# A change to a kernel

A Trainium2 kernel in raw Bass. Each change is traced through the code before it is run; then its result is given, and at the end why.

## The inputs

From the reference program:

~~~python
D_MODEL = 1024
BATCH = 1
SEQ = 512
DEPTH = 2
GRID_W = 64
CTX_LEN = 256
EXPAND = 2
D_INNER = EXPAND * D_MODEL
HG_HEAD_DIM = 128
HG_HEADS = D_INNER // HG_HEAD_DIM
HG_STREAMS = 5
FT_GROUPS = 8
FT_GROUP_DIM = D_INNER // FT_GROUPS
CHUNK = 64
N_MIXERS = 2
N_HGRN = (DEPTH + 1) // 2
N_FOURIER = DEPTH // 2
EPS = 1e-6
DEPTH_2 = 1
N_META = 16
D_RNN = 1024
N_RNN_HEADS = 4
RNN_HEAD_DIM = D_RNN // N_RNN_HEADS
RNN_CONV_WIDTH = 4
RG_LRU_C = 8.0
D_CONV = 1024
CONV_WIDTH = 31
D_FF = 2816
FFN_RESIDUAL_WEIGHT = 0.5
IN_SIZES = (D_RNN, D_RNN, D_CONV, D_CONV, D_MODEL, D_MODEL)
IN_TOTAL = sum(IN_SIZES)
IN_SPLITS = tuple(int(v) for v in np.cumsum(IN_SIZES)[:-1])
_drawn_inputs = setup_inputs
def setup_inputs(seed=0):
    out = dict(first_inputs(seed))
    for name, value in second_inputs(seed + 1).items():
        if name != "x":
            out[name + "_2"] = value
    return out
def setup_inputs(seed=0):
    import zlib
    import numpy as np
    out = dict(_drawn_inputs(seed))
    spreads = {}
    factors = {'ctx': 7.924,
     'c_ctx': 8.0,
     'ada_b': 4.779,
     'norm_g': 3.14,
     'hg_lb_logits': 6.511,
     'hg_norm_g': 4.358,
     'ffn1_norm_2': 6.461,
     'mix_norm_2': 6.388,
     'b_in_2': 9.824,
     'rnn_conv_b_2': 12.127,
     'rg_b_a_2': 61.123,
     'rg_b_x_2': 49.451,
     'conv_dw_b_2': 64.0,
     'conv_ln_g_2': 61.368,
     'conv_ln_b_2': 200.0,
     'conv_b_proj_2': 200.0,
     'ffn2_norm_2': 21.987,
     'final_norm_2': 21.067}
    for name, (base, spread) in spreads.items():
        noise = np.random.default_rng([zlib.crc32(name.encode()), seed]).standard_normal(out[name].shape)
        drawn = base * np.exp(spread * noise) if base else spread * noise
        out[name] = __import__('jax').numpy.asarray(drawn.astype(out[name].dtype))
    for name, factor in factors.items():
        out[name] = (out[name] * factor).astype(out[name].dtype)
    return out
~~~

## The kernel

This version passes the check below. Parts that the changes do not touch are left out, as marked.

~~~python
from contextlib import ExitStack
import numpy as np
import concourse.bass as bass
from concourse import mybir
F32 = mybir.dt.float32
F32R = mybir.dt.float32r
I32 = mybir.dt.int32
ALU = mybir.AluOpType
ACT = mybir.ActivationFunctionType
ds = bass.ds
P = 128
D = 1024
KD = D // P
E = 2048
HEADS = E // P
T = 512
TT = T // P
TC = 256
# ... lines 19 to 23 left out
TM = META + T
# ... lines 25 to 34 left out
_sizes = [("c", 2 * KD), ("ada_b0", 16), ("gate_b", 16), ("ada_b1", 16), ("norm_g0", KD), ("norm_g1", KD),
          ("lb", 2 * 2 * HEADS), ("hg_g", 1), ("final_g", KD), ("ffn1_g", KD), ("mix_g", KD),
          ("b_in", 48), ("rw", RW * KD), ("rb", KD), ("b_a", KD), ("b_x", KD), ("lam", KD),
          ("dw", DW * KD), ("dwb", KD), ("ln_g", KD), ("ln_b", KD), ("cpb", KD), ("ffn2_g", KD),
          ("out_g", KD)]
VEC = {}
_at = 0
for _n, _s in _sizes:
# ... lines 43 to 49 stand in the diff
        self.eng, self.sem, self.base, self.i, self.per, self.n = eng, sem, 0, 0, 0, 0
    def mark(self, instruction):
        instruction.then_inc(self.sem, 1)
        self.n += 1
    def wait(self):
        self.eng.wait_ge(self.sem, self.i * self.per + self.base + self.n)
    def link(self, instruction):
        self.mark(instruction)
        self.wait()
    def enter(self, i, per):
        self.base += self.n
        self.n, self.i, self.per = 0, i, per
    def leave(self, trips):
        assert self.n == self.per, f"{self.sem.name}: {self.n} signals an iteration, not {self.per}"
        self.base += trips * self.per
        self.n, self.i, self.per = 0, 0, 0
# ... lines 66 to 68 left out
    def take(self, name, shape, dt=F32):
        size = int(np.prod(shape[1:])) * 4
        tensor = self.nc.alloc_sbuf_tensor_at(name, shape, dt, offset=self.at)
        self.at += (size + 31) // 32 * 32
        return tensor
# ... lines 74 to 77 left out
def program(nc, wts, ada_in, gate_in, x_in, ctx_in, meta_in, vec_in, mask_in, ident_in, dft_in, chan_in, out):
    nblocks = wts.shape[0]
    with ExitStack() as top:
        def sem(name):
            return top.enter_context(nc.semaphore(name))
        g = Region(nc, (nc.sbuf_base + 63) // 64 * 64)
        w_raw = g.take("w_raw", [P, 2, BLK])
        w_hi = g.take("w_hi", [P, 2, BLK], F32R)
        w_lo = g.take("w_lo", [P, 2, BLK], F32R)
        vec = g.take("vec", [P, NVEC])
        ones_d = g.take("ones_d", [P, P])
        ones_h = g.take("ones_h", [P, P])
# ... lines 90 to 95 stand in the diff
        scale = g.take("scale", [P, 3, KD])
        csil = g.take("csil", [P, KD, 2])
        c_hi = g.take("c_hi", [P, KD, 2], F32R)
        c_lo = g.take("c_lo", [P, KD, 2], F32R)
        lbt = g.take("lbt", [P, 6, 2 * HEADS])
# ... lines 101 to 147 left out
        n2 = {k: b.take(f"n2_{k}", [P, 2 if k == "tmp" else 1, TM]) for k in ("sum", "sq", "tmp")}
        n_hi, n_lo = b.take("n_hi", [P, KD, TM], F32R), b.take("n_lo", [P, KD, TM], F32R)
# ... lines 150 to 154 left out
        a_hi, a_lo = m.take("a_hi", [P, KD, T], F32R), m.take("a_lo", [P, KD, T], F32R)
        gate = m.take("gate", [P, 2, KD, T])
        mk = m.over()
        cv = mk.take("cv", [P, KD, T])
        gvs, ggs = mk.take("gvs", [P, TM]), mk.take("ggs", [P, TM])
        vpad = mk.take("vpad", [P, DW - 1 + TM])
        xpad = mk.take("xpad", [P, 2, RW - 1 + TM + 1])
        xr = mk.take("xr", [P, 2, TM])
# ... lines 163 to 172 stand in the diff
        w_loaded = [sem(f"w_loaded{s}") for s in range(2)]
        hi_ready = [sem(f"hi_ready{s}") for s in range(2)]
        lo_ready = [sem(f"lo_ready{s}") for s in range(2)]
        w_used = [sem(f"w_used{s}") for s in range(2)]
        phase_over = sem("phase_over")
        vec_in_s, x_in_s, xc_in_s, const_in_s, dft_in_s, chan_in_s, x1_in_s, meta_in_s, out_s = [
            sem(n) for n in ("vec_loaded", "x_loaded", "ctx_loaded", "const_loaded", "dft_loaded",
                             "chan_loaded", "x1_loaded", "meta_loaded", "out_stored")]
        ident_in_s = sem("ident_loaded")
        ADA_LOADS = [(ada_raw[0][:, 0:3], 0, 3), (ada_raw[0][:, 3:6], 3, 6), (ada_raw[1][:, 0:3], 6, 9),
                     (ada_raw[1][:, 3:6], 9, 12), (ada_raw[1][:, 6:8], 12, 14), (ada_raw[1][:, 8:10], 14, 16)]
        ada_loaded = [sem(f"ada_loaded{n}") for n in range(len(ADA_LOADS))]
        gate_loaded, gate_used = sem("gate_loaded"), sem("gate_used")
        consts_set = sem("consts_set")
        small = {e: sem(f"small_{e}") for e in ("act", "dve")}
        own_s = {e: sem(f"own_{e}") for e in ("act", "dve")}
        ada_done = sem("ada_done")
        acc_free = sem("acc_free")
        pe_scan, act_scan, dve_scan = sem("pe_scan"), sem("act_scan"), sem("dve_scan")
        PE_SCAN, ACT_SCAN, DVE_SCAN = 18, 7, 11
        gates_ready = sem("gates_ready")
        y_ready, y_hi_ready = sem("y_ready"), sem("y_hi_ready")
        z_taken = sem("z_taken")
        def residual_sems(tag):
            return {k: sem(f"{tag}_{k}") for k in ("res", "sq", "add")}
        def norm_sems(tag):
            return {k: sem(f"{tag}_{k}") for k in ("sum", "mean", "root", "tmp", "hi", "lo")}
        N0, N0C, N1, NFIN, NF1, NMIX, NF2, NOUT = [
            norm_sems(t) for t in ("n0", "n0c", "n1", "nfin", "nf1", "nmix", "nf2", "nout")]
        R0, R0C, RC, RF, RA, RD1, RM, RD2 = [
# ... lines 203 to 214 stand in the diff
            return t[:, j] if isinstance(j, int) else t[:, ds(j, 1)].rearrange("p a n -> p (a n)")
        def rate(j):
            return rgc[:, 6:8].rearrange("p a k -> p (a k)")[:, ds(j, 1)]
        class Stream:
            def __init__(self):
                self.base, self.i, self.per = 0, 0, 0
            def enter(self, i, per):
                self.i, self.per = i, per
            def leave(self, trips):
                self.base += trips * self.per
                self.i = self.per = 0
            def slot(self, k):
                return k % 2, self.i * (self.per // 2) + (self.base // 2 + k // 2)
            def wait_done(self, eng, k):
                s, use = self.slot(k)
                eng.wait_ge(w_used[s], use + 2)
        block = top.enter_context(nc.Block())
        @block.sync
        def _(sp):
# ... lines 234 to 243 left out
        def _(pool):
# ... lines 245 to 251 left out
            pool.wait_ge(w_used[1], 3 * HEADS + 1)
# ... lines 253 to 258 left out
            pool.wait_ge(NOUT["lo"], KD)
# ... lines 260 to 262 left out
        def _(pe):
            st = Stream()
            over = [0]
            def phase_end():
                over[0] += 1
                pe.drain().then_inc(phase_over, 1)
                pe.wait_ge(phase_over, 3 * over[0])
# ... lines 270 to 275 left out
            def take(k):
                s, use = st.slot(k)
                pe.wait_ge(lo_ready[s], use + 2)
                return s
            def tiles(s, outs, xs, ks, start, stop, first=0):
                for n, k in enumerate(ks):
                    c = slice((first + n) * P, (first + n + 1) * P)
                    last = three(outs, w_hi[:, s, c], w_lo[:, s, c], *xs(k),
                                 start=start and n == 0, stop=stop and n == len(ks) - 1)
                return last
            def whole(hi, lo, a=0, b=T):
                return lambda k: ([hi[:, k, a:b]], [lo[:, k, a:b]])
# ... lines 288 to 321 left out
            def as_cut(N, xs):
                def of(k):
                    pe.wait_ge(N["lo"], k + 1)
                    return xs(k)
                return of
            def pe_head(i, j):
                def free(k):
                    pe.wait_ge(acc_free, i * 6 + (k + 1))
                def project(k, part):
# ... lines 331 to 333 left out
                    if part == "a":
                        s = take(k)
                        free(k)
                        xs = whole(h_hi, h_lo)
                        tiles(s, [ps[:, a]], as_cut(N0, xs) if j is None and k == 0 else xs, range(4), True, False)
                    elif part == "b":
                        xs = whole(h_hi, h_lo)
# ... lines 341 to 344 left out
                    elif part == "c":
                        xs = whole(hc_hi, hc_lo, 0, TC)
# ... lines 347 to 359 left out
                def dve(n):
                    pe.wait_ge(dve_scan, j * DVE_SCAN + n)
# ... lines 362 to 424 left out
                def norm():
# ... lines 426 to 434 left out
                project(4, "b"); output(); project(5, "ada"); norm()
            st.enter(0, 6)
            pe_head(0, None)
            st.leave(1)
            with pe.Fori(0, HEADS - 1) as j:
                st.enter(j, 6)
                pe_head(j + 1, j)
            st.leave(HEADS - 1)
# ... lines 443 to 449 stand in the diff
                        o = bank2(2 * a) if n == TM else [ps[:, 2 * a]]
# ... lines 451 to 457 stand in the diff
            residual(RC, KD // 2, 2, whole(y_hi, y_lo), T)
            mean(N1, T, n1["sum"][:, 0])
            pe.wait_ge(N1["lo"], KD)
            pe.wait_ge(dft_split["dve"], 2)
            phase_end()
            def pe_group(i, j):
                def project(k):
# ... lines 465 to 468 left out
                    tiles(s, [ps[:, k % 2]], whole(g_hi, g_lo), range(8), True, True).then_inc(w_used[s], 1)
# ... lines 470 to 507 left out
            residual(RF, KD // 2, 2, whole(y_hi, y_lo), T)
            mean(NFIN, T, n1["sum"][:, 0])
            phase_end()
            mean(NF1, TM, n2["sum"][:, 0])
            def feed_forward(tags, N, last_tag, n):
                inner = halved(n_hi, n_lo) if n == TM else whole(n_hi, n_lo, META, TM)
# ... lines 514 to 529 stand in the diff
            feed_forward(("f1a", "f1b", "f1c"), NF1, RD1, TM)
            mean(NMIX, TM, n2["sum"][:, 0])
            pe.wait_ge(NMIX["lo"], KD)
            phase_end()
            with pe.Fori(0, KD // 2) as i:
                st.enter(i, 14)
                for k in range(12):
                    s = take(k)
                    pe.wait_ge(mx_acc, i * 14 + (k + 1 if k else 2))
                    if k < 6:
                        tiles(s, bank2(2 * (k % 2)), halved(n_hi, n_lo), range(KD), True, True
                              ).then_inc(w_used[s], 1)
                    else:
                        tiles(s, [ps[:, 2 * (k % 2)]], whole(n_hi, n_lo, META, TM), range(KD), True, True
                              ).then_inc(w_used[s], 1)
                for k in (12, 13):
                    s = take(k)
                    if k == 12:
                        pe.wait_ge(mx_dve, i * 12 + 4)
                    pe.wait_ge(mx_acc, i * 14 + (k + 1))
                    for m_ in range(2):
                        last = tiles(s, bank2((4 if k == 12 else 0) + 2 * m_), halved(xr_hi, xr_lo),
# ... lines 552 to 574 stand in the diff
            mean(NOUT, T, n2["sum"][:, 0])
        @block.scalar
        def _(act):
            st = Stream()
            over = [0]
            own = Own(act, own_s["act"])
            run = nc.scalar.activation
            def phase_end():
                over[0] += 1
                act.drain().then_inc(phase_over, 1)
                act.wait_ge(phase_over, 3 * over[0])
            def cut(k):
                s, use = st.slot(k)
                act.wait_ge(w_loaded[s], use * 16 + 16)
                act.wait_ge(w_used[s], use + 1)
                run(w_hi[:, s], w_raw[:, s], ACT.Copy).then_inc(hi_ready[s], 1)
            def after(k):
                st.wait_done(act, k)
                cut(k + 2)
            def root(N, acc, rt_):
                act.wait_ge(N["mean"], 1)
                run(rt_, acc, ACT.Sqrt, bias=eps[:]).then_inc(N["root"], 1)
            def norm_hi(N, hi, tmp, shift):
                for k in range(KD):
                    act.wait_ge(N["tmp"], k + 1)
                    run(hi(k), tmp(k), ACT.Identity, bias=shift(k)).then_inc(N["hi"], 1)
            def squares(R, src, sq):
                for k in range(KD):
                    if k:
                        act.wait_ge(R["add"], k)
                    run(sq, src(k), ACT.Square).then_inc(R["sq"], 1)
            def square_one(R, m_, src, sq, credit):
                act.wait_ge(R["res"], m_ + (1 + credit))
                act.wait_ge(R["add"], m_ + 2)
                run(sq, src, ACT.Square).then_inc(R["sq"], 1)
# ... lines 610 to 617 stand in the diff
            act.wait_ge(small["act"], 1)
            run(c_hi[:], csil[:], ACT.Copy).then_inc(small["act"], 1)
            act.wait_ge(consts_set, 2)
            run(lbt[:, 1:3], lbt[:, 1:3], ACT.Exp).then_inc(small["act"], 1)
            act.wait_ge(consts_set, 3)
            run(rgc[:, 1], rgc[:, 0], ACT.Exp, scale=-1.0).then_inc(small["act"], 1)
# ... lines 624 to 635 left out
            def act_head(i, j, f):
                def pe(n):
                    act.wait_ge(pe_scan, j * PE_SCAN + n)
                def dve(n):
                    act.wait_ge(dve_scan, j * DVE_SCAN + n)
                def stage(k):
# ... lines 642 to 645 left out
                    if k == 0:
                        if j is not None:
                            pe(2)
                        run(q_st[:], a, ACT.Silu).then_inc(acc_free, 1)
# ... lines 650 to 654 left out
                    elif k == 3:
# ... lines 656 to 658 left out
                        run(v_st[:, 0:TC], c[:, 0:TC], ACT.Copy).then_inc(acc_free, 1)
                    elif k == 4:
                        if j is not None:
                            act.wait_ge(z_taken, j + 1)
                        run(z_st[:], a, ACT.Silu).then_inc(acc_free, 1)
                    else:
                        run(row(ada1, i), c[:, 0:2], ACT.Identity, bias=col("ada_b1", i))
                        run(row(gates, i), c[:, 2:4], ACT.Identity, bias=col("gate_b", i)).then_inc(acc_free, 1)
                def copy(n, dst, src):
                    if j is not None:
                        pe(n)
                        run(dst, src, ACT.Copy).then_inc(act_scan, 1)
                def squares_of_output():
                    if j is not None:
                        pe(17)
                        run(osq[:], ps[:, 7], ACT.Square).then_inc(act_scan, 1)
# ... lines 675 to 710 left out
            def residual(R, trips, nb, src, sq, sums, ahead=True):
                def one(i):
                    for a in range(2):
                        for q in range(nb):
                            if ahead or not isinstance(i, int):
                                after(a * nb + q)
                        if sums:
                            square_one(R, i * 2 + a, src(i * 2 + a), sq, 2)
                if ahead:
                    with act.Fori(0, trips) as i:
                        st.enter(i, 2 * nb)
                        one(i)
                    st.leave(trips)
                else:
                    with act.Fori(0, trips - 1) as i:
                        st.enter(i, 2 * nb)
                        one(i)
                    st.leave(trips - 1)
                    one_last = trips - 1
                    for a in range(2):
                        if sums:
                            square_one(R, one_last * 2 + a, src(one_last * 2 + a), sq, 2)
# ... lines 733 to 741 left out
            def act_group(i, j):
                def pe(n):
                    act.wait_ge(pe_ft, j * 5 + n)
                def dve(n):
                    act.wait_ge(dve_ft, j * 8 + (n + 1))
                def stage(k):
# ... lines 748 to 756 left out
                    else:
                        run(zf_st[:, k - 2], ps[:, k % 2], ACT.Silu).then_inc(ft_acc, 1)
                def hi(n, dst, src):
                    if j is not None:
                        pe(n)
                        run(dst, src, ACT.Copy).then_inc(act_ft, 1)
                def tail(m_):
# ... lines 764 to 766 left out
                    run(o_sb[:], ps[:, 5 + 2 * m_, 0:256], ACT.Copy).then_inc(act_ft, 1)
                    dve(5 + 2 * m_)
                    run(row(y_hi, j * 2 + m_), yg[:], ACT.Copy).then_inc(act_ft, 1)
# ... lines 770 to 796 left out
            act.wait_ge(NFIN["sum"], 1)
            root(NFIN, ps[:, 6], n1["sq"][:, 0])
            phase_end()
            for k in range(KD):
                act.wait_ge(RA["res"], k + 1)
                if k:
                    act.wait_ge(RA["add"], k)
                run(n2["sq"][:, 0], hb[:, k], ACT.Square).then_inc(RA["sq"], 1)
            def block_norm(N, n):
                act.wait_ge(N["sum"], 1)
                if n == TM:
                    root(N, ps[:, 6:8, 0:HALF], halves(n2["sq"][:, 0]))
                    norm_hi(N, lambda k: n_hi[:, k], lambda k: n2["tmp"][:, k % 2], lambda k: zero[:])
                else:
                    root(N, ps[:, 6], n2["sq"][:, 0, 0:T])
                    norm_hi(N, lambda k: n_hi[:, k, META:TM], lambda k: n2["tmp"][:, k % 2, 0:T],
                            lambda k: zero[:])
# ... lines 814 to 829 stand in the diff
                    residual(last_R if final else RP[tag], KD // 2, 1,
                             lambda m_: row(hb, m_)[:, c0:TM], n2["sq"][:, 0, 0:n], final,
                             not (final and last))
            block_norm(NF1, TM)
            feed_forward(("f1a", "f1b", "f1c"), RD1, TM, False)
            block_norm(NMIX, TM)
# ... lines 836 to 842 stand in the diff
                    acc = ps[:, b0:b0 + 2, 0:HALF] if n == TM else ps[:, b0]
                    run(halves(dst) if n == TM else dst, acc, func, bias=bias).then_inc(mx_acc, 1)
                def b_in(kind, a):
                    return col("b_in", i * 2 + (kind * KD + a))
                def dve(n):
                    act.wait_ge(mx_dve, i * 12 + n)
                for a in range(2):
                    after(a)
                    out_of(a, xpad[:, a, RW - 1:RW - 1 + TM], ACT.Identity, b_in(0, a))
                after(2)
                for a in range(2):
                    dve(1 + a)
                    run(xr_hi[:, a], xr[:, a], ACT.Copy).then_inc(mx_act, 1)
# ... lines 856 to 870 left out
                after(12)
                for a in range(2):
                    last = run(halves(rr[:, a]), ps[:, 4 + 2 * a:6 + 2 * a, 0:HALF], ACT.Sigmoid,
                               bias=col("b_a", i * 2 + a))
                last.then_inc(mx_acc, 1)
                after(13)
                for a in range(2):
                    last = run(halves(ii[:, a]), ps[:, 2 * a:2 * a + 2, 0:HALF], ACT.Sigmoid,
# ... lines 879 to 916 stand in the diff
            block_norm(NF2, T)
            feed_forward(("f2a", "f2b", "f2c"), RD2, T, True)
            act.wait_ge(NOUT["sum"], 1)
            root(NOUT, ps[:, 6], n2["sq"][:, 0, 0:T])
        @block.vector
        def _(dve):
# ... lines 923 to 926 left out
            tt, ts, stt = v.tensor_tensor, v.tensor_scalar, v.scalar_tensor_tensor
            def phase_end():
                over[0] += 1
                dve.drain().then_inc(phase_over, 1)
                dve.wait_ge(phase_over, 3 * over[0])
            def cut(k):
                s, use = st.slot(k)
                dve.wait_ge(hi_ready[s], use + 1)
                tt(w_lo[:, s], w_raw[:, s], w_hi[:, s].bitcast(F32), ALU.subtract).then_inc(lo_ready[s], 1)
            def after(k):
                cut(k + 2)
            def sum_squares(R, n, acc, sq):
                for k in range(n):
                    dve.wait_ge(R["sq"], k + 1)
                    if k:
                        dve.wait_ge(R["add"], k)
                        tt(acc, acc, sq, ALU.add).then_inc(R["add"], 1)
                    else:
                        v.tensor_copy(acc, sq).then_inc(R["add"], 1)
            def norm_apply(N, src, gain, shift, tmp, rt_, hi, lo):
                dve.wait_ge(N["root"], 1)
                own.link(v.reciprocal(rt_, rt_))
                for k in range(KD + 1):
                    if k < KD:
                        if k > 1:
                            dve.wait_ge(N["lo"], k - 1)
                        stt(tmp(k), src(k), gain(k), rt_, ALU.mult, ALU.mult).then_inc(N["tmp"], 1)
                    if k:
                        dve.wait_ge(N["hi"], k)
                        stt(lo(k - 1), tmp(k - 1), shift(k - 1), hi(k - 1).bitcast(F32), ALU.add, ALU.subtract
                            ).then_inc(N["lo"], 1)
            def open_sums(R, acc, sq):
                v.memset(acc, 0.0).then_inc(R["add"], 1)
                v.memset(sq, 0.0).then_inc(R["sq"], 1)
            def add_square(R, m_, acc, sq):
                dve.wait_ge(R["sq"], m_ + 1)
                dve.wait_ge(R["add"], m_ + 1)
                tt(acc, acc, sq, ALU.add).then_inc(R["add"], 1)
            def close_sums(R, N, acc, sq):
                dve.wait_ge(R["sq"], KD + 1)
                dve.wait_ge(R["add"], KD + 1)
                tt(acc, acc, sq, ALU.add).then_inc(N["sum"], 1)
            for s in range(2):
                dve.sem_inc(lo_ready[s], 1)
# ... lines 971 to 983 stand in the diff
            own.link(tt(lbt[:, 0], lb[:, 0], lb[:, 1], ALU.max))
            tt(lbt[:, 1:3], lb, lbt[:, 0:1].broadcast_to([P, 2, 2 * HEADS]), ALU.subtract).then_inc(consts_set, 1)
            lam = vec[:, VEC["lam"]:VEC["lam"] + KD]
            own.link(ts(rgc[:, 0], lam, -1.0, None, ALU.mult))
            tt(rgc[:, 0], rgc[:, 0], lam, ALU.max).then_inc(consts_set, 1)
            dve.wait_ge(small["act"], 2)
            tt(c_lo[:], csil[:], c_hi[:].bitcast(F32), ALU.subtract).then_inc(consts_set, 1)
# ... lines 991 to 1011 left out
            dve.sem_inc(N0["sum"], 1)
            sum_squares(R0C, KD, st_sum[:, 1, 0:TC], st_sq[:, 0:TC])
            dve.wait_ge(R0C["add"], KD)
            dve.sem_inc(N0C["sum"], 1)
# ... lines 1016 to 1035 left out
            def dve_head(i, j, f):
# ... lines 1037 to 1087 left out
                def passed(g_):
# ... lines 1089 to 1091 left out
                    for x, n in enumerate(range(2 * g_, min(2 * g_ + 2, 5))):
                        if n == 0:
                            own.mark(v.tensor_copy(states[:, 0], acc[:, 0:2]))
                        else:
                            if x or g_ == 0:
                                own.wait()
                            for d in range(2):
                                tile_ = ORDER[d][n]
# ... lines 1100 to 1167 left out
            def residual(R, trips, nb, out_row, factor, n, sums, N=None, ahead=True):
                if sums:
                    open_sums(R, *sums)
                def one(i, cuts):
                    for a in range(2):
                        for q in range(nb):
                            if cuts:
                                after(a * nb + q)
                        st.wait_done(dve, a * nb + nb - 1)
                        r_ = out_row(i * 2 + a)
                        acc = ps[:, 2 * a:2 * a + 2, 0:HALF] if n == TM else ps[:, 2 * a]
                        r_ = halves(r_) if n == TM else r_
                        stt(r_, acc, factor(i * 2 + a), r_, ALU.mult, ALU.add).then_inc(R["res"], 1)
                        if sums:
                            add_square(R, i * 2 + a, *sums)
                n_loop = trips if ahead else trips - 1
                with dve.Fori(0, n_loop) as i:
                    st.enter(i, 2 * nb)
                    one(i, True)
                st.leave(n_loop)
                if not ahead:
                    st.enter(0, 2 * nb)
                    one(trips - 1, False)
                    st.leave(1)
                if sums:
                    close_sums(R, N, *sums)
# ... lines 1194 to 1207 left out
            def dve_group(i, j):
                def lo(n, dst, src, hi):
                    if j is not None:
                        dve.wait_ge(act_ft, j * 8 + n)
                        tt(dst, src, hi.bitcast(F32), ALU.subtract).then_inc(dve_ft, 1)
# ... lines 1213 to 1215 left out
                def mirror(m_):
# ... lines 1217 to 1219 left out
                    dve.wait_ge(act_ft, j * 8 + (5 + 2 * m_))
# ... lines 1221 to 1224 left out
                    dve.wait_ge(dve_ft, j * 8 + (5 + 2 * m_))
                    tt(yg[:], yf[:], zf_st[:, m_], ALU.mult).then_inc(dve_ft, 1)
                    dve.wait_ge(act_ft, j * 8 + (6 + 2 * m_))
# ... lines 1228 to 1255 left out
            for k in range(KD):
                stt(hb[:, k, META:TM], x1[:, k], col("final_g", k), n1["sq"][:, 0], ALU.mult, ALU.mult
                    ).then_inc(RA["res"], 1)
            sum_squares(RA, KD, n2["sum"][:, 0], n2["sq"][:, 0])
            dve.wait_ge(RA["add"], KD)
            dve.sem_inc(NF1["sum"], 1)
            def block_norm(N, name, n):
                c0 = TM - n
                norm_apply(N, lambda k: hb[:, k, c0:TM], lambda k: col(name, k), lambda k: zero[:],
                           lambda k: n2["tmp"][:, k % 2, 0:n], n2["sq"][:, 0, 0:n],
                           lambda k: n_hi[:, k, c0:TM], lambda k: n_lo[:, k, c0:TM])
# ... lines 1267 to 1284 stand in the diff
                    final = tag == tags[-1]
                    sums = (n2["sum"][:, 0, 0:n], n2["sq"][:, 0, 0:n]) if final else None
                    residual(last_R if final else RP[tag], KD // 2, 1, lambda m_: row(hb, m_)[:, c0:TM],
                             lambda m_: 0.5, n, sums, N, not (final and last))
            block_norm(NF1, "ffn1_g", TM)
            feed_forward(("f1a", "f1b", "f1c"), RD1, NMIX, TM, False)
# ... lines 1291 to 1294 left out
            with dve.Fori(0, KD // 2) as i:
                st.enter(i, 14)
                own.enter(i, PER["mix"])
                def staged(k):
                    dve.wait_ge(mx_acc, i * 14 + (k + 3))
                def mine(n):
                    dve.wait_ge(mx_dve, i * 12 + n)
                def actv(n):
                    dve.wait_ge(mx_act, i * 8 + n)
# ... lines 1304 to 1311 left out
                def product(a):
                    staged(3 + 2 * a)
                    tt(vpad[:, DW - 1:DW - 1 + TM], gvs[:], ggs[:], ALU.mult).then_inc(mx_dve, 1)
# ... lines 1315 to 1317 left out
                for a in range(2):
                    staged(a)
                    for t in range(RW):
# ... lines 1321 to 1326 left out
                        else:
                            stt(xr[:, a], src, w_, xr[:, a], ALU.mult, ALU.add).then_inc(mx_dve, 1)
                after(2)
                for a in range(2):
                    actv(1 + a)
                    tt(xr_lo[:, a], xr[:, a], xr_hi[:, a].bitcast(F32), ALU.subtract).then_inc(mx_dve, 1)
# ... lines 1333 to 1342 left out
                product(1)
                taps = [(1, t) for t in range(DW)]
                for k, count in ((9, 6), (10, 7), (11, 7), (12, 6), (13, 5)):
                    after(k)
                    for _ in range(count):
# ... lines 1348 to 1358 stand in the diff
                    own.link(v.tensor_tensor_scan(pp[:, a], rr[:, a], ii[:, a], 0.0, ALU.mult, ALU.add))
                    tt(yst[:, a], yst[:, a], pp[:, a, META:TM], ALU.mult).then_inc(mx_dve, 1)
                for a in range(2):
                    actv(7 + a)
                    tt(row(a_lo, i * 2 + a), yst[:, a], row(a_hi, i * 2 + a).bitcast(F32), ALU.subtract
                       ).then_inc(mx_dve, 1)
# ... lines 1365 to 1411 stand in the diff
            block_norm(NF2, "ffn2_g", T)
            feed_forward(("f2a", "f2b", "f2c"), RD2, NOUT, T, True)
            dve.wait_ge(NOUT["root"], 1)
            own.link(v.reciprocal(n2["sq"][:, 0, 0:T], n2["sq"][:, 0, 0:T]))
            for k in range(KD):
                stt(fin[:, k], hb[:, k, META:TM], col("out_g", k), n2["sq"][:, 0, 0:T], ALU.mult, ALU.mult
                    ).then_inc(NOUT["lo"], 1)
def _cols(a):
    return np.asarray(a).reshape(-1, P).T
def _blocks(w, ks=None):
    w = np.asarray(w)
    k, m = w.shape[0] // P, w.shape[1] // P
    tiles = w.reshape(k, P, m, P).transpose(2, 1, 0, 3)
# ... lines 1425 to 1432 left out
def _stream(i):
# ... lines 1434 to 1460 left out
        w = np.asarray(i[name][0]).reshape(4, 2, P, 2, P).transpose(0, 2, 3, 1, 4).reshape(4, P, 4 * P)
        heads.append(np.concatenate([w, np.zeros_like(w)], axis=2))
    for n in range(KD // 2):
        a, b = 2 * n, 2 * n + 1
# ... lines 1465 to 1472 stand in the diff
def _ada(i):
    a0, a1 = _blocks(i["ada_w"][0])[0], _blocks(i["ada_w"][1])[0]
    return np.ascontiguousarray(a0[:16]), np.concatenate([a0[16:], a1[16:]])
def _vectors(i):
    c = np.stack([_cols(i["c"][0]), _cols(i["c_ctx"])], axis=2).reshape(P, 2 * KD)
# ... lines 1478 to 1502 left out
    return masks, np.eye(P, dtype=np.float32), np.ascontiguousarray(seq), np.ascontiguousarray(chan)
# ... lines 1504 to 1520 left out
~~~

## The check

Each version is built for the chip and then run in the instruction-level simulator with its race detector on. The run must end, and the outputs must be finite and agree with the reference within bounds. A version can fail by a data race, a semaphore race, a deadlock, NaN or inf, wrong values, a read of memory that it has not written, or a refusal by the build. The simulator fills memory that was never written with NaN and refuses most reads of bytes that still belong to an earlier tile.

## Change 1, to the kernel above

~~~diff
--- before.py
+++ after.py
@@ -43,7 +43,7 @@
     VEC[_n] = _at
     _at += _s
 NVEC = _at
-PER = {"head": 25, "mix": 80}
+PER = {"head": 25, "mix": 72}
 ORDER = ((0, 1, 2, 3, 4), (1, 0, 5, 4, 3))
 class Own:
     def __init__(self, eng, sem):
@@ -90,6 +90,7 @@
         ident = g.take("ident", [P, P])
         eps = g.take("eps", [P, 1])
         zero = g.take("zero", [P, 1])
+        tiny = g.take("tiny", [P, 1])
         ada0 = g.take("ada0", [P, 16, 2])
         ada1 = g.take("ada1", [P, 16, 2])
         gates = g.take("gates", [P, 16, 2])
@@ -163,10 +164,10 @@
         xr_hi, xr_lo = mk.take("xr_hi", [P, 2, TM], F32R), mk.take("xr_lo", [P, 2, TM], F32R)
         yst = mk.take("yst", [P, 2, T])
         rr, ii = mk.take("rr", [P, 2, TM]), mk.take("ii", [P, 2, TM])
-        pp, dd = mk.take("pp", [P, 2, TM]), n2["tmp"][:, 0]
+        pp = mk.take("pp", [P, 2, TM])
         m = m.over()
         mg_hi, mg_lo = m.take("mg_hi", [P, KD, T], F32R), m.take("mg_lo", [P, KD, T], F32R)
-        mt = m.take("mt", [P, 2, T])
+        mt, centred_sq = m.take("mt", [P, 2, T]), m.take("centred_sq", [P, KD, T])
         m = b.over()
         fin = m.take("fin", [P, KD, T])
         ps = top.enter_context(nc.psum_tensor("ps", [P, 8, T], F32))
@@ -203,12 +204,16 @@
             residual_sems(t) for t in ("r0", "r0c", "rc", "rf", "ra", "rd1", "rm", "rd2")]
         ft_acc, pe_ft, act_ft, dve_ft = sem("ft_acc"), sem("pe_ft"), sem("act_ft"), sem("dve_ft")
         dft_split = {e: sem(f"dft_split_{e}") for e in ("act", "dve")}
-        ffn = {t: {k: sem(f"{t}_{k}") for k in ("gate", "up", "hi", "lo")}
-               for t in ("f1a", "f1b", "f1c", "f2a", "f2b", "f2c")}
+        ffn = {}
+        for f_ in ("f1", "f2"):
+            sems = {k: sem(f"{f_}_{k}") for k in ("gate", "up", "hi", "lo")}
+            ffn |= {f"{f_}{c}": (sems, n_ * 8) for n_, c in enumerate("abc")}
         RP = {t: {"res": sem(f"{t}_res")} for t in ("f1a", "f1b", "f2a", "f2b")}
         mx_acc, mx_act, mx_dve = sem("mx_acc"), sem("mx_act"), sem("mx_dve")
         ln_pe, ln_act, ln_dve = sem("ln_pe"), sem("ln_act"), sem("ln_dve")
-        mg_dve, mg_act = sem("mg_dve"), sem("mg_act")
+        ln_norm, ln_silu, ln_hi, ln_lo = [sem(f"ln_{n}") for n in ("norm", "silu", "hi", "lo")]
+        YA = {"res": sem("projection_read")}
+        mg_sum, mg_hi_s, mg_lo_s = sem("mg_sum"), sem("mg_hi_done"), sem("mg_lo_done")
         def col(name, j, n=1):
             return vec[:, ds(VEC[name] + j, n)]
         def row(t, j):
@@ -443,7 +448,7 @@
             pe_head(None, HEADS - 1)
             pe.wait_ge(dve_scan, HEADS * DVE_SCAN)
             phase_end()
-            def residual(R, trips, nb, xs, n, nk=KD):
+            def residual(R, trips, nb, xs, n, nk=KD, done=0):
                 with pe.Fori(0, trips) as i:
                     st.enter(i, 2 * nb)
                     for a in range(2):
@@ -451,7 +456,7 @@
                         for q in range(nb):
                             s = take(a * nb + q)
                             if q == 0:
-                                pe.wait_ge(R["res"], i * 2 + (a + 1))
+                                pe.wait_ge(R["res"], i * 2 + (done + a + 1))
                             tiles(s, o, xs, range(q * KD, q * KD + nk), q == 0, q == nb - 1
                                   ).then_inc(w_used[s], 1)
                 st.leave(trips)
@@ -514,16 +519,16 @@
                 xs = as_cut(N, inner)
                 hs = halved(hid_hi, hid_lo) if n == TM else whole(hid_hi, hid_lo, META, TM)
                 for tag, count in zip(tags, FF_GROUPS):
-                    S = ffn[tag]
+                    S, before = ffn[tag]
                     with pe.Fori(0, count) as i:
                         st.enter(i, 2)
                         for k, reader in ((0, "gate"), (1, "up")):
                             s = take(k)
-                            pe.wait_ge(S[reader], i + 1)
+                            pe.wait_ge(S[reader], i + (before + 1))
                             o = bank2(2 * k) if n == TM else [ps[:, 2 * k]]
                             tiles(s, o, xs if k == 0 else inner, range(KD), True, True).then_inc(w_used[s], 1)
                     st.leave(count)
-                    pe.wait_ge(S["lo"], count + 1)
+                    pe.wait_ge(S["lo"], before + count + 1)
                     R = RP.get(tag, last_tag)
                     residual(R, KD // 2, 1, hs, n, count)
                     pe.wait_ge(R["res"], KD + 2)
@@ -552,23 +557,20 @@
                                      range(2), True, True, 2 * m_)
                     last.then_inc(w_used[s], 1)
             st.leave(KD // 2)
-            phase_end()
-            pe.wait_ge(ln_dve, 1)
-            nc.tensor.matmul(ps[:, 6], ones_d[:], n2["sum"][:, 0, 0:T], start=True, stop=True).then_inc(ln_pe, 1)
-            pe.wait_ge(ln_dve, 1 + KD + 1)
-            nc.tensor.matmul(ps[:, 7], ones_d[:], n2["sum"][:, 0, 0:T], start=True, stop=True).then_inc(ln_pe, 1)
-            pe.wait_ge(ln_dve, 2 + 3 * KD)
-            phase_end()
-            with pe.Fori(0, KD) as i:
-                st.enter(i, 2)
-                s = take(0)
-                pe.wait_ge(mg_dve, i * 3 + 1)
-                tiles(s, [ps[:, 0]], whole(a_hi, a_lo), range(KD), True, True).then_inc(w_used[s], 1)
-                s = take(1)
-                tiles(s, [ps[:, 2]], whole(n_hi, n_lo), range(KD), True, True).then_inc(w_used[s], 1)
-            st.leave(KD)
-            pe.wait_ge(mg_dve, KD * 3 + 1)
-            residual(RM, KD // 2, 1, whole(mg_hi, mg_lo), T)
+            pe.wait_ge(mx_dve, (KD // 2 - 1) * 12 + 7)
+            pe.wait_ge(mx_acc, KD // 2 * 14 + 1)
+            for k in range(KD):
+                last = nc.tensor.matmul(ps[:, 6], ones_d[:], cv[:, k], start=k == 0, stop=k == KD - 1)
+            last.then_inc(ln_pe, 1)
+            phase_end()
+            residual(YA, 2, 1, whole(a_hi, a_lo), T)
+            for k in range(KD):
+                pe.wait_ge(ln_act, k + 1)
+                last = nc.tensor.matmul(ps[:, 7], ones_d[:], centred_sq[:, k], start=k == 0, stop=k == KD - 1)
+            last.then_inc(ln_pe, 1)
+            residual(YA, 2, 1, whole(a_hi, a_lo), T, done=4)
+            residual(YA, KD // 2, 1, as_cut({"lo": ln_lo}, whole(n_hi, n_lo)), T, done=8)
+            residual(RM, KD // 2, 1, as_cut({"lo": mg_lo_s}, whole(mg_hi, mg_lo)), T)
             mean(NF2, T, n2["sum"][:, 0])
             phase_end()
             feed_forward(("f2a", "f2b", "f2c"), NF2, RD2, T)
@@ -610,8 +612,8 @@
             for sem_ in (acc_free, ft_acc, mx_acc):
                 act.sem_inc(sem_, 2)
             act.sem_inc(act_scan, ACT_SCAN)
-            for tag in ffn:
-                act.sem_inc(ffn[tag]["gate"], 1)
+            for tag in ("f1a", "f2a"):
+                act.sem_inc(ffn[tag][0]["gate"], 1)
             act.wait_ge(vec_in_s, 16)
             run(csil[:], vec[:, VEC["c"]:VEC["c"] + 2 * KD].rearrange("p (k n) -> p k n", n=2), ACT.Silu
                 ).then_inc(small["act"], 1)
@@ -814,16 +816,16 @@
             def feed_forward(tags, last_R, n, last):
                 c0 = TM - n
                 for tag, count in zip(tags, FF_GROUPS):
-                    S = ffn[tag]
+                    S, before = ffn[tag]
                     with act.Fori(0, count) as i:
                         st.enter(i, 2)
                         after(0)
                         acc = ps[:, 0:2, 0:HALF] if n == TM else ps[:, 0]
                         dst = halves(sg[:]) if n == TM else sg[:, 0:n]
-                        act.wait_ge(S["up"], i + 1)
+                        act.wait_ge(S["up"], i + (before + 1))
                         run(dst, acc, ACT.Silu).then_inc(S["gate"], 1)
                         after(1)
-                        act.wait_ge(S["up"], i + 2)
+                        act.wait_ge(S["up"], i + (before + 2))
                         run(row(hid_hi, i)[:, c0:TM], hid[:, 0:n], ACT.Copy).then_inc(S["hi"], 1)
                     st.leave(count)
                     final = tag == tags[-1]
@@ -836,7 +838,7 @@
             phase_end()
             with act.Fori(0, KD // 2) as i:
                 st.enter(i, 14)
-                own.enter(i, 2)
+                own.enter(i, 4)
                 def out_of(k, dst, func, bias):
                     n = TM if k < 6 else T
                     b0 = 2 * (k % 2)
@@ -879,38 +881,48 @@
                                bias=col("b_x", i * 2 + a))
                 last.then_inc(mx_acc, 1)
                 act.wait_ge(mx_acc, i * 14 + 16)
+                dve(6)
                 for a in range(2):
                     own.link(run(pp[:, a], rr[:, a], ACT.Tanh, scale=rate(i * 2 + (KD + a))))
-                    run(rr[:, a], rr[:, a], ACT.Exp, scale=rate(i * 2 + a)).then_inc(mx_act, 1)
+                    own.link(run(rr[:, a], rr[:, a], ACT.Exp, scale=rate(i * 2 + a)))
+                    run((gvs, ggs)[a][:], rr[:, a], ACT.Square).then_inc(mx_act, 1)
                 for a in range(2):
                     dve(7 + a)
-                    run(pp[:, a], pp[:, a], ACT.Sqrt).then_inc(mx_act, 1)
+                    run(pp[:, a], pp[:, a], ACT.Sqrt, bias=tiny[:]).then_inc(mx_act, 1)
                 for a in range(2):
                     dve(9 + a)
                     run(row(a_hi, i * 2 + a), yst[:, a], ACT.Copy).then_inc(mx_act, 1)
             st.leave(KD // 2)
             own.leave(KD // 2)
             phase_end()
-            act.wait_ge(ln_pe, 1)
-            for k in range(KD):
-                act.wait_ge(ln_dve, 2 + k)
-                run(n2["sq"][:, 0, 0:T], cv[:, k], ACT.Square).then_inc(ln_act, 1)
-            act.wait_ge(ln_dve, 2 + KD)
+            with act.Fori(0, 2) as i:
+                st.enter(i, 2)
+                for a in range(2):
+                    after(a)
+                    for n in (2 * a, 2 * a + 1):
+                        act.wait_ge(ln_dve, i * 4 + (n + 1))
+                        run(row(centred_sq, i * 4 + n), row(cv, i * 4 + n), ACT.Square).then_inc(ln_act, 1)
+            st.leave(2)
             act.wait_ge(ln_pe, 2)
             run(n2["sq"][:, 0, 0:T], ps[:, 7], ACT.Sqrt, bias=eps[:]).then_inc(ln_act, 1)
-            for k in range(KD):
-                act.wait_ge(ln_dve, 3 + KD + 2 * k)
-                run(cv[:, k], cv[:, k], ACT.Silu, bias=col("ln_b", k)).then_inc(ln_act, 1)
-                act.wait_ge(ln_act, KD + 2 + 2 * k)
-                run(n_hi[:, k, 0:T], cv[:, k], ACT.Copy).then_inc(ln_act, 1)
-            phase_end()
-            with act.Fori(0, KD) as i:
+            with act.Fori(0, 2) as i:
                 st.enter(i, 2)
-                after(0)
-                after(1)
-                act.wait_ge(mg_dve, i * 3 + 3)
-                run(row(mg_hi, i), mt[:, 0], ACT.Copy).then_inc(mg_act, 1)
-            st.leave(KD)
+                for a in range(2):
+                    after(a)
+                    for n in (2 * a, 2 * a + 1):
+                        act.wait_ge(ln_norm, i * 4 + (n + 1))
+                        run(row(cv, i * 4 + n), row(cv, i * 4 + n), ACT.Silu, bias=col("ln_b", i * 4 + n)
+                            ).then_inc(ln_silu, 1)
+                        act.wait_ge(ln_silu, i * 4 + (n + 1))
+                        run(row(n_hi, i * 4 + n)[:, 0:T], row(cv, i * 4 + n), ACT.Copy).then_inc(ln_hi, 1)
+            st.leave(2)
+            with act.Fori(0, KD // 2) as i:
+                st.enter(i, 2)
+                for a in range(2):
+                    after(a)
+                    act.wait_ge(mg_sum, i * 2 + (a + 1))
+                    run(row(mg_hi, i * 2 + a), mt[:, a], ACT.Copy).then_inc(mg_hi_s, 1)
+            st.leave(KD // 2)
             residual(RM, KD // 2, 1, lambda m_: row(hb, m_)[:, META:TM], n2["sq"][:, 0, 0:T], True)
             act.wait_ge(NF2["sum"], 1)
             phase_end()
@@ -971,13 +983,14 @@
             for R in (RC, RF, RM, RD1, RD2, *RP.values()):
                 dve.sem_inc(R["res"], 2)
             dve.sem_inc(dve_ft, 1)
-            dve.sem_inc(mg_dve, 1)
-            for tag in ffn:
-                dve.sem_inc(ffn[tag]["up"], 1)
-                dve.sem_inc(ffn[tag]["lo"], 1)
+            dve.sem_inc(YA["res"], 2)
+            for tag in ("f1a", "f2a"):
+                dve.sem_inc(ffn[tag][0]["up"], 1)
+                dve.sem_inc(ffn[tag][0]["lo"], 1)
             v.memset(ones_d[:], 1.0 / D)
             v.memset(ones_h[:], 1.0 / P)
             v.memset(eps[:], EPS)
+            v.memset(tiny[:], 2.0 ** -100)
             v.memset(zero[:], 0.0).then_inc(consts_set, 1)
             dve.wait_ge(vec_in_s, 16)
             lb = vec[:, VEC["lb"]:VEC["lb"] + 4 * HEADS].rearrange("p (n c) -> p n c", n=2)
@@ -1267,18 +1280,18 @@
             def feed_forward(tags, last_R, N, n, last):
                 c0 = TM - n
                 for tag, count in zip(tags, FF_GROUPS):
-                    S = ffn[tag]
+                    S, before = ffn[tag]
                     with dve.Fori(0, count) as i:
                         st.enter(i, 2)
                         after(0)
                         after(1)
                         st.wait_done(dve, 1)
-                        dve.wait_ge(S["gate"], i + 2)
-                        dve.wait_ge(S["lo"], i + 1)
+                        dve.wait_ge(S["gate"], i + (before + 2))
+                        dve.wait_ge(S["lo"], i + (before + 1))
                         acc = ps[:, 2:4, 0:HALF] if n == TM else ps[:, 2]
                         a, b_ = (halves(hid[:]), halves(sg[:])) if n == TM else (hid[:, 0:n], sg[:, 0:n])
                         tt(a, acc, b_, ALU.mult).then_inc(S["up"], 1)
-                        dve.wait_ge(S["hi"], i + 1)
+                        dve.wait_ge(S["hi"], i + (before + 1))
                         tt(row(hid_lo, i)[:, c0:TM], hid[:, 0:n], row(hid_hi, i)[:, c0:TM].bitcast(F32),
                            ALU.subtract).then_inc(S["lo"], 1)
                     st.leave(count)
@@ -1348,11 +1361,8 @@
                         tap(*taps.pop(0))
                 for a in range(2):
                     actv(3 + a)
-                    own.mark(tt(ii[:, a], ii[:, a], xr[:, a], ALU.mult))
-                    own.link(ts(dd[:], pp[:, a], 1.0, None, ALU.add))
-                    own.link(v.reciprocal(dd[:], dd[:]))
-                    own.link(stt(pp[:, a], pp[:, a], 2.0, dd[:], ALU.mult, ALU.mult))
-                    ts(pp[:, a], pp[:, a], 2.0 ** -100, None, ALU.max).then_inc(mx_dve, 1)
+                    tt(ii[:, a], ii[:, a], xr[:, a], ALU.mult)
+                    stt(pp[:, a], (gvs, ggs)[a][:], 1.0, pp[:, a], ALU.add, ALU.mult).then_inc(mx_dve, 1)
                 for a in range(2):
                     actv(5 + a)
                     own.link(tt(ii[:, a], ii[:, a], pp[:, a], ALU.mult))
@@ -1365,47 +1375,48 @@
             st.leave(KD // 2)
             own.leave(KD // 2)
             phase_end()
-            lsum, lsq = n2["sum"][:, 0, 0:T], n2["sq"][:, 0, 0:T]
-            for k in range(KD):
-                if k == 0:
-                    own.link(v.tensor_copy(lsum, cv[:, 0]))
-                elif k < KD - 1:
-                    own.link(tt(lsum, lsum, cv[:, k], ALU.add))
-                else:
-                    tt(lsum, lsum, cv[:, k], ALU.add).then_inc(ln_dve, 1)
+            lroot = n2["sq"][:, 0, 0:T]
+            def gated(i, a, done):
+                m_ = i * 2 + (a + done)
+                after(a)
+                st.wait_done(dve, a)
+                tt(row(gate[:, 0], m_), ps[:, 2 * a], row(gate[:, 0], m_), ALU.mult).then_inc(YA["res"], 1)
             dve.wait_ge(ln_pe, 1)
-            for k in range(KD):
-                tt(cv[:, k], cv[:, k], ps[:, 6], ALU.subtract).then_inc(ln_dve, 1)
-                dve.wait_ge(ln_act, k + 1)
-                if k == 0:
-                    own.link(v.tensor_copy(lsum, lsq))
-                elif k < KD - 1:
-                    own.link(tt(lsum, lsum, lsq, ALU.add))
-                else:
-                    tt(lsum, lsum, lsq, ALU.add).then_inc(ln_dve, 1)
+            with dve.Fori(0, 2) as i:
+                st.enter(i, 2)
+                for a in range(2):
+                    for n in (2 * a, 2 * a + 1):
+                        tile_ = row(cv, i * 4 + n)
+                        tt(tile_, tile_, ps[:, 6], ALU.subtract).then_inc(ln_dve, 1)
+                    gated(i, a, 0)
+            st.leave(2)
             dve.wait_ge(ln_act, KD + 1)
-            own.link(v.reciprocal(lsq, lsq))
-            for k in range(KD):
-                stt(cv[:, k], cv[:, k], col("ln_g", k), lsq, ALU.mult, ALU.mult).then_inc(ln_dve, 1)
-                dve.wait_ge(ln_act, KD + 3 + 2 * k)
-                tt(n_lo[:, k, 0:T], cv[:, k], n_hi[:, k, 0:T].bitcast(F32), ALU.subtract).then_inc(ln_dve, 1)
-            phase_end()
-            with dve.Fori(0, KD) as i:
+            own.link(v.reciprocal(lroot, lroot))
+            with dve.Fori(0, 2) as i:
                 st.enter(i, 2)
-                own.enter(i, 1)
-                after(0)
-                after(1)
-                st.wait_done(dve, 0)
-                dve.wait_ge(mg_dve, i * 3 + 1)
-                own.mark(tt(mt[:, 0], ps[:, 0], row(gate[:, 0], i), ALU.mult))
-                st.wait_done(dve, 1)
-                stt(mt[:, 1], ps[:, 2], col("cpb", i), row(gate[:, 1], i), ALU.add, ALU.mult).then_inc(mg_dve, 1)
-                dve.wait_ge(mg_dve, i * 3 + 2)
-                tt(mt[:, 0], mt[:, 0], mt[:, 1], ALU.add).then_inc(mg_dve, 1)
-                dve.wait_ge(mg_act, i + 1)
-                tt(row(mg_lo, i), mt[:, 0], row(mg_hi, i).bitcast(F32), ALU.subtract).then_inc(mg_dve, 1)
-            st.leave(KD)
-            own.leave(KD)
+                for a in range(2):
+                    gated(i, a, 4)
+                    for n in (2 * a, 2 * a + 1):
+                        stt(row(cv, i * 4 + n), row(cv, i * 4 + n), col("ln_g", i * 4 + n), lroot,
+                            ALU.mult, ALU.mult).then_inc(ln_norm, 1)
+                    for n in (2 * a, 2 * a + 1):
+                        dve.wait_ge(ln_hi, i * 4 + (n + 1))
+                        tt(row(n_lo, i * 4 + n)[:, 0:T], row(cv, i * 4 + n),
+                           row(n_hi, i * 4 + n)[:, 0:T].bitcast(F32), ALU.subtract).then_inc(ln_lo, 1)
+            st.leave(2)
+            with dve.Fori(0, KD // 2) as i:
+                st.enter(i, 2)
+                for a in range(2):
+                    m_ = i * 2 + a
+                    after(a)
+                    st.wait_done(dve, a)
+                    stt(mt[:, a], ps[:, 2 * a], col("cpb", m_), row(gate[:, 1], m_), ALU.add, ALU.mult
+                        ).then_inc(YA["res"], 1)
+                    dve.wait_ge(YA["res"], i * 2 + (a + KD + 3))
+                    tt(mt[:, a], mt[:, a], row(gate[:, 0], m_), ALU.add).then_inc(mg_sum, 1)
+                    dve.wait_ge(mg_hi_s, m_ + 1)
+                    tt(row(mg_lo, m_), mt[:, a], row(mg_hi, m_).bitcast(F32), ALU.subtract).then_inc(mg_lo_s, 1)
+            st.leave(KD // 2)
             residual(RM, KD // 2, 1, lambda m_: row(hb, m_)[:, META:TM], lambda m_: 1.0, T,
                      (n2["sum"][:, 0, 0:T], n2["sq"][:, 0, 0:T]), NF2)
             phase_end()
@@ -1465,8 +1476,7 @@
         out += [wi[0, a], wi[0, b], wi[2, a], wi[3, a], wi[2, b], wi[3, b], wi[1, a], wi[1, b],
                 wi[4, a], wi[5, a], wi[4, b], wi[5, b], heads[0][n], heads[1][n]]
     rn, cp = _blocks(i["rnn_w_proj_2"][0])[0], _blocks(i["conv_w_proj_2"][0])[0]
-    for m in range(KD):
-        out += [rn[m], cp[m]]
+    out += [*rn, *cp]
     out += list(_blocks(i["w_out_2"][0])[0])
     out += feed_forward("ffn2")
     return np.stack(out)
~~~

### Trace

1. The diff in order.
   - `PER["mix"]` 80→72.
   - New `tiny`; `dd` dropped; `centred_sq` added after `mt`.
   - `ffn` semaphores shared per half with an offset `before`.
   - New semaphores `ln_norm/silu/hi/lo`, `YA["res"]`, `mg_sum/hi/lo`; `mg_dve/mg_act` gone.
   - PE: `residual` gains `done`. Column sums of `cv` go into bank 6 before the phase end. Projections run as `residual(YA…)` on banks 0 and 2, squares into bank 7, then RM behind `as_cut` on `mg_lo_s`. One `phase_end` and `pe.wait_ge(mg_dve, KD * 3 + 1)` are removed.
   - ACT: `own` 2→4 per trip, Square into `gvs/ggs`, Sqrt with bias `tiny`, three new loops.
   - DVE: shorter decay term, three new loops.
   - Host: order `[*rn, *cp]`.

2. Do the own counts agree? DVE loses one mark and three links for each `a`, eight in all: 80-8=72. ACT has two links for each of two `a`, giving 4. Both agree.

3. Is the new algebra right? With a=exp(-x), (1+a²)·tanh(x)=1-a², which equals the old 2·tanh/(1+tanh). The floor of 2^-100 becomes an added bias. `tiny` is set before the `consts_set` increment on DVE, beside `eps`. The values hold.

4. Can Square overwrite `gvs/ggs` while `product` reads them? `mx_dve` in a trip goes 1,2 for the conv, 3,4 for `xr_lo`, 5,6 for the products. `dve(6)` therefore follows the last product. The DVE reads signal 7 and 8, and ACT waits for both before the next trip. The unmarked `tt(ii…)` precedes the signalled stt in DVE's strict FIFO, and the later `actv(5+a)` chain depends on that signal. Closed.

5. Shared `ffn` semaphores: offsets are 0, 8, 16. In group b, PE at i=0 waits `gate` for 9 = 1 initial + 8 from group a. `lo` at its end is 8+8+1=17, also the exact total. Groups of 8, 8 and 6 cover 2816/128=22. Consistent.

6. Bank 6 before the phase end: the last mix trip uses banks 4 to 7 for `b_a`. `mx_acc` starts at 2; three trips give 44, twelve more give 56, and the `b_a` read gives 57 = `KD // 2 * 14 + 1`. `mx_dve` 36+7=43 follows every tap on `cv`. Both operands are fp32 and the chain is k=0 start, k=7 stop. Ordered.

7. Which memory overlaps? By its name and use `over` appears to start a region at the parent's position, though its body is left out. On that reading `mg_hi` (16384 bytes) lies exactly on `cv`. ACT writes `mg_hi` row 0 after `mg_sum` reaches 1. DVE signals that after all `n_lo` subtractions, each of which waited on ACT's copies; PE read `cv` before the phase end. `centred_sq` spans offsets 20480 to 36864, over `xr_lo` to `pp`, dead after the phase end, and ends below `pp`'s 40160. No reader is disturbed.

8. Streams: PE, ACT and DVE each run 2+2+4 trips of 2 blocks, 16 blocks, as the old 8 trips did. Host order gives rn 0..7 then cp 0..7. `phase_end` is removed once from each engine, so `3 * over[0]` stays matched.

9. Does the chain deadlock? DVE subtracts tiles 0 and 1, then `after(0)` needs ACT's cut of block 2, which needs `w_used` of block 0, and PE's block 0 needs `YA["res"]`≥1 (2 initial). PE's bank-7 chain needs `ln_act` 1..8; these come from ACT's first loop, whose last `after` needs blocks 2 and 3, already done. Sqrt makes `ln_act` 9, matching `KD + 1`. In the second loop `ln_norm` 1,2 lead to `ln_hi` 1,2 and then `ln_lo`. Block 8 needs `ln_lo`≥8, all produced in DVE's second loop before its third. No cycle.

10. Bank reuse inside YA: the initial count is 2. Block 2 waits for 3, the read of block 0. Block 6 (done=4, i=1, a=0) waits for 7, the read of block 4. Block 8 waits for 9, the read of block 6. Block 15 (done=8, i=3, a=1) waits for 6+8+2=16, the read of block 13. DVE's own wait `i * 2 + (a + KD + 3)` is 11 at the start, its own ninth increment plus 2. Good within YA.

11. Is bank reuse also held from YA to RM? DVE reads of cp block 14 (m_=6, bank 0) and block 15 (m_=7, bank 2) raise `YA["res"]` to 17 and 18. No printed PE wait asks for 17 or 18. RM's first block is stream block 16 and writes `ps[:, 0]` with start=True. Its waits are:
    - `take(0)`: `lo_ready` for block 16, raised by DVE's `after(0)` at i=3, a=0. That line stands before `st.wait_done` and `stt(mt[:, a], ps[:, 2 * a]…)` in the same pass, so it does not cover the read.
    - `pe.wait_ge(R["res"], 1)`: RM was preset to 2, met at once.
    - `as_cut` at k=0: `mg_lo_s`≥1, met by m_=0 long before.

12. Could something indirect order it? PE's last YA wait was 16, the m_=5 read. `w_used` runs from PE to DVE, the wrong way. `mg_lo_s`≥7 would cover the m_=6 read, but it is waited only before the k=6 product; k=0 to 5 have already written bank 0. The second RM block, bank 2, is safe because k=7 of the first waited for 8. Thus one pair stays open: DVE reading bank 0 for m_=6 and PE's first RM matmul into bank 0. The old `mg_dve` wait for 25 covered it; removing it opened the gap.

13. Does block 15's matmul time hide it? It makes the overlap unlikely in time, yet is no synchronisation. The Trainium skill's PSUM page asks for a semaphore guard by bank × quadrant and says the hardware neither arbitrates nor stalls such collisions.

14. Weighing: counts, values, space and progress all close. The bank-0 read of the seventh conv projection against the first output-projection matmul has no ordering edge on any schedule, so a detector based on ordering should report it. The remaining chance of passing is that the detector judges by actual time. Forecast: a data race on PSUM bank 0.

Verdict before the run: it fails with a data race (chance of passing: 12 in 100).

### Result

The version failed with a data race.

~~~text
PsumBankConflict: PSUM bank conflict (core 0): PE WRITE(ps) and the earlier DVE READ(ps) both use PSUM bank 0, partitions 0-31, and nothing orders them: the earlier instruction is DVE instruction #2076 and engine PE is only synchronized with DVE instructions through #2075.
Prior Instruction I-7961 : DVE TensorScalarPtr out=[dt.float32@mt_148_set:[[1024, 128], [1, 512]]] in=[dt.float32@ps_set:[[4096, 128], [1, 512]], dt.float32@vec_52_set:R[DVE_tmp_7968][[577, 128], [1, 1]], dt.float32@gate_133_set:R[DVE_tmp_7976][[8192, 128], [1, 512]]] op0=AluOpType.add reverse0=False op1=AluOpType.mult reverse1=False apply_transpose=False is_tensor_scalar_addr=False is_scalar_tensor_tensor=True is_tensor_tensor_scan=False negate_second_output=False  update:S[projection_read]++1
Current Instruction I-3317 :  PE Matmult wait:S[mg_lo_done]>=1 out=[dt.float32@ps_set:[[4096, 128], [1, 512]]] in=[dt.float32r@mg_hi_146_set:[[4096, 128], [1, 512]], dt.float32r@w_hi_50_set:[[2048, 128], [1, 128]]] start_tensor_calc=True stop_tensor_calc=False tile_size=(128, 128) tile_position=(0, 0) 
~~~

## Trying a fix

Steps 11 and 12 found this. I-7961 is the conv projection's read of `ps`, raising `projection_read`; I-3317 is the first output-projection matmul, waiting only for `mg_lo_done` 1. PE must wait for `YA["res"]` at 2 + 2 * 8 = 18, covering both banks.

~~~diff
--- before.py
+++ after.py
@@ -571,4 +571,5 @@
             residual(YA, 2, 1, whole(a_hi, a_lo), T, done=4)
             residual(YA, KD // 2, 1, as_cut({"lo": ln_lo}, whole(n_hi, n_lo)), T, done=8)
+            pe.wait_ge(YA["res"], 2 * KD + 2)
             residual(RM, KD // 2, 1, as_cut({"lo": mg_lo_s}, whole(mg_hi, mg_lo)), T)
             mean(NF2, T, n2["sum"][:, 0])
~~~

The preset of 2 plus eight gated reads and eight conv reads makes 18, so the wait holds PE until banks 0 and 2 are read. Reaching 18 needs only stream blocks up to 15 and the ACT and DVE steps for earlier rows, none of which waits for the output projection, so no deadlock follows. No count or space changes. The remaining risk is a later fault hidden behind this one, in the output projection or second feed-forward. Chance of passing: 88 in 100.

The patched version passed the check.

The run confirms the cure and reports no later fault; the patched version was not run on a chip. "must wait for `YA["res"]` at 2 + 2 * 8 = 18" is too strong: 17 closes bank 0, and `mg_lo_s` at 8 already guarded bank 2. The wait for 18 also puts the first seven products (k=0 to 6) after the read of bank 2, which nothing requires, since they write only bank 0. "needs only stream blocks up to 15" is false: `after(0)` and `after(1)` at i=3 also need the cuts of blocks 16 and 17, which wait for no output projection.

## Why change 1 failed

Two engines that use one PSUM bank and quadrant must be ordered; the Trainium skill's PSUM page says that the chip does not arbitrate: an overlap raises `PSUM_COLLISION` and mostly gives the reader wrong data. Before the change `pe.wait_ge(mg_dve, KD * 3 + 1)` ordered this seam. A chip is exposed whenever timing lets the two meet (not run).

The trace in hindsight. The forecast was right. Step 11 decided it, and step 12 named the pair that the detector reported.

Step 7 is false in its extents: "`centred_sq` spans offsets 20480 to 36864" leaves out `mg_lo`. With `mg_hi`, `mg_lo` and `mt` first (16384 + 16384 + 4096), it spans 36864 to 53248. "`pp`'s 40160" is also wrong: with TM = 528, `pp` ends at 56544. The claim that it lies over `xr_lo` to `pp` survives.

Step 7 rests on the unprinted `over`, and step 5 on the unprinted `FF_GROUPS`. The passing run of the patched version found no fault from either in the simulator, nor from what steps 4, 6 and 9 closed.

To carry over. When consecutive PSUM loops are moved from one credit semaphore to another, check that the first write under the new semaphore is ordered, directly or through other waits, after the last read of that bank counted by the old one. A preset credit and a signal issued just before that read do not cover it.
